# A change to a kernel

A Trainium2 kernel in Tile. Each change is traced through the code before it is run; then its result is given, and at the end why.

## The inputs

From the reference program:

~~~python
D_MODEL = 1024
BATCH = 1
SEQ = 512
DEPTH = 2
DEC_BATCH = 1
DEC_SEQ = 256
PAST_LEN = 128
HEAD_DIM = 64
A_WIDTH = D_MODEL // 2
A_HEADS = A_WIDTH // HEAD_DIM
B_WIDTH = D_MODEL - A_WIDTH
IN_AB = 3 * A_WIDTH + 3 * B_WIDTH
DILATED_BRANCHES = ((128, 1), (512, 4), (2048, 16))
CONV_WIDTH = 3
ROPE_THETA = 500000.0
ROPE_DIM = HEAD_DIM // 4
RWKV_HEAD = 64
RWKV_HEADS = D_MODEL // RWKV_HEAD
DECAY_LORA = 64
AAA_LORA = 64
GATE_LORA = 128
GN_EPS = 64e-5
N_MEM = 256
CA_HEADS = 4
CA_HEAD_DIM = D_MODEL // CA_HEADS
FF_RAW = -(-8 * D_MODEL // 3)
D_FF = -(-FF_RAW // 256) * 256
N_EVEN = (DEPTH + 1) // 2
N_ODD = DEPTH // 2
RMS_EPS = 1e-6
NEG_INF = -1e30
kernel_name = 'hybrid_dilated_conv_rwkv7_encoder'
~~~

The reference program's inputs, by name, type and shape:

~~~text
x_prompt: float32 [1, 512, 1024]
x_sample: float32 [1, 256, 1024]
mem_prompt: float32 [1, 256, 1024]
mem_sample: float32 [1, 256, 1024]
norm_mix: float32 [2, 1024]
norm_cross: float32 [2, 1024]
norm_mem: float32 [2, 1024]
norm_ffn: float32 [2, 1024]
norm_final: float32 [1024]
ab_w_in: float32 [1, 1024, 3072]
ab_w_out: float32 [1, 1024, 1024]
ab_conv: float32 [1, 3, 512]
rw_mu: float32 [1, 6, 1024]
rw_wr: float32 [1, 1024, 1024]
rw_wk: float32 [1, 1024, 1024]
rw_wv: float32 [1, 1024, 1024]
rw_wo: float32 [1, 1024, 1024]
rw_w0: float32 [1, 2, 1024]
rw_w1: float32 [1, 2, 1024, 64]
rw_w2: float32 [1, 2, 64, 1024]
rw_a0: float32 [1, 2, 1024]
rw_a1: float32 [1, 2, 1024, 64]
rw_a2: float32 [1, 2, 64, 1024]
rw_g1: float32 [1, 1024, 128]
rw_g2: float32 [1, 128, 1024]
rw_kk: float32 [1, 1024]
rw_ka: float32 [1, 1024]
rw_rk: float32 [1, 16, 64]
rw_lnx_w: float32 [1, 1024]
rw_lnx_b: float32 [1, 1024]
ca_wq: float32 [2, 1024, 1024]
ca_wkv: float32 [2, 1024, 2048]
ca_wo: float32 [2, 1024, 1024]
ffn_wgu: float32 [2, 1024, 5632]
ffn_wdown: float32 [2, 2816, 1024]
~~~

## The kernel

This version passes the check below. Parts that the changes do not touch are left out, as marked.

~~~python
from contextlib import ExitStack, contextmanager
import concourse.bass as bass
import concourse.tile as tile
from concourse import mybir
from concourse.masks import make_identity
F32 = mybir.dt.float32
F32R = mybir.dt.float32r
I32 = mybir.dt.int32
AF = mybir.ActivationFunctionType
OP = mybir.AluOpType
AX = mybir.AxisListType
PSUM = bass.MemoryType.PSUM
D = 1024
KT = 8
SP, SS = 512, 256
T = SP + SS
SEQS = ((0, SP), (SP, T))
NMEM = 256
DFF = 2816
RMS_EPS = 1e-6
class Net:
    def __init__(self, ctx, tc, a, xs=None):
        self.ctx, self.tc, self.nc, self.a = ctx, tc, tc.nc, a
        nc = self.nc
        pool = lambda name, bufs=1, **kw: ctx.enter_context(tc.tile_pool(name=name, bufs=bufs, **kw))
        self.cst = pool("cst")
        self.tp = pool("tp", 2)
        self.open_x()
        with self.dense():
            self.consts()
    def big(self, name):
        pool, n = self.bigs
        return pool.tile([128, 12 * 65], F32, name=name, tag="t", bufs=n)[:, :T]
    def open_x(self):
        self.res = self.tc.tile_pool(name="res", bufs=1, side="right")
        pool = self.res.__enter__()
        self.x = [pool.tile([128, T], F32, name=f"x{m}") for m in range(KT)]
    def close_x(self):
        self.res.__exit__(None, None, None)
        self.x = None
    @contextmanager
    def dense(self):
        with ExitStack() as c:
            pool = lambda name, bufs=1, **kw: c.enter_context(self.tc.tile_pool(name=name, bufs=bufs, reuse_waits="tile", **kw))
            self.wp = pool("wp", 2)
            self.xsp = pool("xsp")
            self.nrm = pool("nrm")
            self.bigs = pool("bigs"), 6
            self.pmm = pool("pmm", 3, space=PSUM)
            self.psm = pool("psm", 2, space=PSUM)
            yield
    @contextmanager
    def phase(self, name="ph"):
        with self.tc.tile_pool(name=name, bufs=1, reuse_waits="tile") as p:
            old, self.ph = getattr(self, "ph", None), p
            yield p
            self.ph = old
    def consts(self):
        nc, a = self.nc, self.a
        self.ident = self.cst.tile([128, 128], F32, name="ident")
        make_identity(nc, self.ident)
        self.ones = self.cst.tile([128, 128], F32, name="ones")
        nc.vector.memset(self.ones, 1.0)
        rows, self.col = [], {}
# ... lines 65 to 76 left out
        self.par = self.cst.tile([128, n_rows], F32, name="par")
        for t0 in range(0, n_rows, 128):
            n = min(128, n_rows - t0)
            stage = self.tp.tile([128, 128], F32, name="pstage", bufs=1)
# ... lines 81 to 90 left out
            ps = self.psm.tile([128, 128], F32, name="sm")
            nc.tensor.transpose(ps[:, :n], stage[:n, :], self.ident[:n, :n])
            nc.vector.tensor_copy(self.par[:, t0:t0 + n], ps[:, :n])
    def p(self, name, i, m):
        c = self.col[name] + i * 8 + m
        return self.par[:, c:c + 1]
    def load_x(self, srcs):
        nc = self.nc
        for src, (s0, s1) in zip(srcs, SEQS):
            for t0 in range(s0, s1, 128):
                st = self.ph.tile([128, D], F32, name="xstage", bufs=3)
                nc.sync.dma_start(st, src[t0 - s0:t0 - s0 + 128, :])
                for h in range(2):
                    ps = self.psm.tile([128, 4, 128], F32, name="sm")
                    for i in range(4):
                        nc.tensor.transpose(ps[:, i, :], st[:, (4 * h + i) * 128:(4 * h + i + 1) * 128], self.ident)
                    for i in range(4):
                        nc.any.tensor_copy(self.x[4 * h + i][:, t0:t0 + 128], ps[:, i, :])
    def rsqrt(self, v, n, eps, scale):
        nc = self.nc
        w = self.tp.tile([128, 16], F32, name="rs_w")
        nc.vector.tensor_scalar(w[:, :n], v, scale, eps, op0=OP.mult, op1=OP.add)
        return self.rsqrt_of(w, n)
    def rsqrt_of(self, w, n):
        nc = self.nc
        y = self.tp.tile([128, 16], F32, name="rs_y")
        t = self.tp.tile([128, 16], F32, name="rs_t")
        b = self.tp.tile([128, 16], I32, name="rs_b")
        nc.vector.tensor_single_scalar(b[:, :n], w[:, :n].bitcast(I32), 1, op=OP.arith_shift_right)
        nc.vector.tensor_scalar(y[:, :n].bitcast(I32), b[:, :n], -1.0, float(0x5f3759df), op0=OP.mult, op1=OP.add)
        for _ in range(4):
            nc.vector.tensor_mul(t[:, :n], y[:, :n], y[:, :n])
            nc.vector.scalar_tensor_tensor(t[:, :n], t[:, :n], -0.5, w[:, :n], op0=OP.mult, op1=OP.mult)
            nc.vector.scalar_tensor_tensor(y[:, :n], t[:, :n], 1.5, y[:, :n], op0=OP.add, op1=OP.mult)
        return y
    def spread(self, y, n):
        nc = self.nc
        bc = self.big("bc").rearrange("p (t c) -> p t c", t=6)
        nc.vector.tensor_copy(bc[:, :n], y[:, :n].unsqueeze(2).to_broadcast([128, n, 128]))
        ps = self.pmm.tile([128, T], F32, name="mm")
        for t in range(n):
            nc.tensor.transpose(ps[:, t * 128:(t + 1) * 128], bc[:, t, :], self.ident)
        r = self.nrm.tile([128, T], F32, name="rstd", bufs=2)
        nc.scalar.copy(r[:, :n * 128], ps[:, :n * 128])
        return r
    def rstd(self, acc, n=6):
        nc = self.nc
        ps = self.psm.tile([128, 8], F32, name="sm")
        for t in range(n):
            nc.tensor.matmul(ps[:, t:t + 1], lhsT=acc[:, t * 128:(t + 1) * 128], rhs=self.ones[:, 0:1],
                             start=True, stop=True)
        return self.spread(self.rsqrt(ps[:, :n], n, RMS_EPS, 1.0 / D), n)
    def split(self, src, g=None, n=T, tag="xs", bufs=16):
        nc = self.nc
        pool = self.xsp if tag == "xs" else self.ph
        hi = pool.tile([128, T], F32R, name=tag, bufs=bufs)
        lo = pool.tile([128, T], F32R, name=tag, bufs=bufs)
        if g is None:
            nc.scalar.copy(hi[:, :n], src)
            nc.vector.tensor_sub(lo[:, :n], src, hi[:, :n].bitcast(F32))
        else:
            nc.scalar.activation(hi[:, :n], src, AF.Copy, scale=g)
            nc.vector.scalar_tensor_tensor(lo[:, :n], src, g, hi[:, :n].bitcast(F32), op0=OP.mult, op1=OP.subtract)
        return hi[:, :n], lo[:, :n]
    def norm_in(self, name, l):
        nc = self.nc
        out, acc = [], None
        for m in range(KT):
            out.append(self.split(self.x[m], self.p(name, l, m)))
            sq = self.big("sq")
            if acc is None:
                acc = self.nrm.tile([128, T], F32, name="acc", bufs=1)
# ... lines 163 to 167 left out
    def wcols(self, w, r0, nk, c0, n):
        nc = self.nc
        W = min(n, 2048 // nk // 128 * 128)
        cw = min(W, 1024 // nk // 128 * 128)
        for g0 in range(c0, c0 + n, W):
            g = min(W, c0 + n - g0)
            raw = self.wp.tile([128, nk, W], F32, name="wraw", bufs=2)
            nc.sync.dma_start(raw[:, :, :g], w[r0:r0 + nk * 128, g0:g0 + g].rearrange("(k p) c -> p k c", p=128))
            yield from self.wsplit(raw, nk, g, cw)
    def wsplit(self, raw, nk, g, cw):
        nc = self.nc
        for j in range(0, g, cw):
            m = min(cw, g - j)
            hi = self.wp.tile([128, nk, cw], F32R, name="whi", bufs=3)
            lo = self.wp.tile([128, nk, cw], F32R, name="wlo", bufs=3)
            nc.scalar.copy(hi[:, :, :m], raw[:, :, j:j + m])
            nc.vector.tensor_sub(lo[:, :, :m], raw[:, :, j:j + m], hi[:, :, :m].bitcast(F32))
            for i in range(0, m, 128):
                yield hi[:, :, i:i + 128], lo[:, :, i:i + 128]
    def mm(self, ps, w, xs, start=True, stop=True, seqs=SEQS):
        nc = self.nc
        hi, lo = w
        n = len(xs)
        for k in range(n):
            xh, xl = xs[k]
            wh, wl = hi[:, k, :], lo[:, k, :]
            for s0, s1 in seqs:
                nc.tensor.matmul(ps[:, s0:s1], lhsT=wh, rhs=xh[:, s0:s1], start=start and k == 0, stop=False)
                nc.tensor.matmul(ps[:, s0:s1], lhsT=wh, rhs=xl[:, s0:s1], start=False, stop=False)
                nc.tensor.matmul(ps[:, s0:s1], lhsT=wl, rhs=xh[:, s0:s1], start=False, stop=stop and k == n - 1)
    def ffn(self, l):
# ... lines 199 to 201 left out
        for h0, h1 in ((0, 8), (8, 16), (16, 22)):
            hid = []
            for j in range(h0, h1, 2):
                wg = self.wcols(gu, 0, 8, j * 128, 256)
                wu = self.wcols(gu, 0, 8, DFF + j * 128, 256)
                for i in range(2):
                    pg = self.pmm.tile([128, T], F32, name="mm")
# ... lines 209 to 213 left out
                    pu = self.pmm.tile([128, T], F32, name="mm")
# ... lines 215 to 220 left out
            for m, w in enumerate(self.wcols(dn, h0 * 128, h1 - h0, 0, D)):
                ps = self.pmm.tile([128, T], F32, name="mm")
                self.mm(ps, w, hid)
                nc.vector.tensor_add(self.x[m], self.x[m], ps)
    def mem_kv(self, l):
        nc, a = self.nc, self.a
        ss = self.tp.tile([128, 4], F32, name="mss")
        st = []
        for t in range(4):
            st.append(self.mst.tile([128, D], F32, name="mst", bufs=4))
            nc.sync.dma_start(st[t], a[("mem_prompt", "mem_sample")[t // 2]][(t % 2) * 128:(t % 2) * 128 + 128, :])
            sq = self.mst.tile([128, D], F32, name="msq", bufs=1)
# ... lines 233 to 237 left out
        for m in range(KT):
            ps = self.psm.tile([128, 512], F32, name="sm")
# ... lines 240 to 242 left out
        K = self.kv.tile([128, KT, 512], F32, name="K")
        V = self.kv.tile([128, 4, D], F32, name="V")
        for m, w in enumerate(self.wcols(a["ca_wkv"][l], 0, 8, 0, 2 * D)):
            ps = self.pmm.tile([128, T], F32, name="mm")
# ... lines 247 to 253 left out
            p2 = self.psm.tile([128, 4, 128], F32, name="sm")
# ... lines 255 to 258 left out
    def ca(self, l, kv):
        nc, a = self.nc, self.a
        K, V = kv
        xs, rstd = self.norm_in("norm_cross", l)
        wq = self.wcols(a["ca_wq"][l], 0, 8, 0, D)
        for h in range(4):
            q = []
            for i in range(2):
                ps = self.pmm.tile([128, T], F32, name="mm")
                self.mm(ps, next(wq), xs)
                q.append(self.ph.tile([128, T], F32, name="q", bufs=3))
                nc.vector.tensor_mul(q[i], ps, rstd)
            pT = self.ph.tile([128, 2, T], F32, name="pT", bufs=1)
            for t2 in range(3):
                s = t2 // 2
                ps = self.psm.tile([128, 2, NMEM], F32, name="sm")
# ... lines 275 to 279 left out
                mx = self.tp.tile([128, 2], F32, name="mx")
                nc.vector.reduce_max(mx, ps, axis=AX.X, negate=True)
                nc.vector.tensor_scalar_mul(mx, mx, 1.0 / 16)
                p = self.ph.tile([128, 2, NMEM], F32, name="p", bufs=2)
                den = self.tp.tile([128, 2], F32, name="den")
# ... lines 285 to 290 left out
                p2 = self.psm.tile([128, 2, 2, 128], F32, name="sm")
# ... lines 292 to 296 left out
            for c in range(2):
                ps = self.pmm.tile([128, T], F32, name="mm")
# ... lines 299 to 303 left out
            for m, w in enumerate(self.wcols(a["ca_wo"][l], h * 256, 2, 0, D)):
                ps = self.pmm.tile([128, T], F32, name="mm")
                self.mm(ps, w, o)
                nc.vector.tensor_add(self.x[m], self.x[m], ps)
    def mixer0_tables(self, pool):
        nc, a = self.nc, self.a
        BF = mybir.dt.bfloat16
        NS = 896
        self.rot = [pool.tile([128, T], F32, name=f"rot{i}") for i in range(2)]
# ... lines 313 to 315 left out
        self.cnt = pool.tile([128, NS], BF, name="cnt")
        self.mask = pool.tile([128, NS], BF, name="mask")
        ph = self.ph
        d = ph.tile([128, NS], I32, name="d")
        b = ph.tile([128, NS], I32, name="b")
        df = ph.tile([128, NS], F32, name="df")
        f = ph.tile([128, NS], F32, name="f")
        g = ph.tile([128, NS], F32, name="g2")
# ... lines 324 to 339 left out
    def mixer0(self):
# ... lines 341 to 345 left out
        def proj(col, scale=1.0, tag="t", bufs=6):
            ps = self.pmm.tile([128, T], F32, name="mm")
            self.mm(ps, next(self.wcols(w_in, 0, 8, col, 128)), xs)
            z = self.big("z") if tag == "t" else self.ph.tile([128, T], F32, name="z", tag=tag, bufs=bufs)
            nc.vector.scalar_tensor_tensor(z, ps, scale, rstd, op0=OP.mult, op1=OP.mult)
            return z
        def rotary(z):
            r = self.big("r")
            nc.vector.stream_shuffle(r, z, shuf)
            nc.vector.tensor_mul(r, r, rot[1])
            nc.gpsimd.tensor_mul(z, z, rot[0])
            nc.vector.tensor_add(z, z, r)
            return z
        for p in range(4):
# ... lines 360 to 362 left out
            V = self.ph.tile([128, 6, 128], F32, name="V0", bufs=2)
            for h in range(2):
                ps = self.psm.tile([128, 3, 128], F32, name="sm")
# ... lines 366 to 368 left out
            py = self.pmm.tile([128, T], F32, name="mm")
            for h in range(2):
                hs = slice(64 * h, 64 * h + 64)
                pts = [self.ph.tile([128, 4, 512], F32, name="pT0", bufs=1), self.ph.tile([128, 2, 256], F32, name="pT1", bufs=1)]
                for s, (s0, s1) in enumerate(SEQS):
                    n = s1 - s0
                    pT = pts[s]
                    for t in range(n // 128):
                        off = 384 - 128 * t
                        ps = self.psm.tile([128, 512], F32, name="sm")
                        nc.tensor.matmul(ps[:, :n], lhsT=q[hs, s0 + t * 128:s0 + t * 128 + 128], rhs=k[hs, s0:s1],
                                         start=True, stop=True)
                        e = self.ph.tile([128, 512], F32, name="e", bufs=3)
                        mx = self.tp.tile([128, 1], F32, name="mx0")
# ... lines 383 to 385 left out
                        den = self.tp.tile([128, 1], F32, name="den0")
# ... lines 387 to 390 left out
                        p2 = self.psm.tile([128, 4, 128], F32, name="sm")
# ... lines 392 to 400 left out
            U = self.ph.tile([128, T + 4], F32, name="U")
# ... lines 402 to 416 left out
            for m in range(KT):
                ps = self.pmm.tile([128, T], F32, name="mm")
# ... lines 419 to 421 left out
    def cw(self, j, p):
        c = self.col["ab_conv"] + 4 * j + p
        return self.par[:, c:c + 1]
    def mixer1_tables(self, c):
        nc = self.nc
        v = c.tile([128, 128], F32, name="cmp")
        nc.gpsimd.iota(v, pattern=[[1, 128]], base=0, channel_multiplier=-1, allow_small_or_imprecise_dtypes=True)
        self.tri = c.tile([128, 2, 128], F32, name="tri")
# ... lines 430 to 436 left out
        self.blk = c.tile([128, 128], F32, name="blk")
# ... lines 438 to 440 left out
        self.fold = c.tile([128, 64], F32, name="fold")
# ... lines 442 to 444 left out
        self.head0 = c.tile([128, 12, 64], mybir.dt.bfloat16, name="head0")
# ... lines 446 to 448 left out
        self.ka = c.tile([128, 2, 8], F32, name="ka2")
        nc.vector.tensor_scalar(self.ka[:, 0, :], self.par[:, k0:k0 + 8], 0.5, None, op0=OP.mult)
        nc.vector.tensor_scalar(self.ka[:, 1, :], self.par[:, k0:k0 + 8], -0.5, 1.0, op0=OP.mult, op1=OP.add)
        self.half = c.tile([128, 4, 8], F32, name="half")
# ... lines 453 to 456 left out
    def mixer1_proj(self, dram, lora):
# ... lines 458 to 460 left out
        for m in range(KT):
            sq = self.big("sq")
            xsave.append(dram.tile([128, T], F32, name=f"xsave{m}"))
            nc.sync.dma_start(xsave[m], self.x[m])
            if acc is None:
                acc = self.nrm.tile([128, T], F32, name="acc", bufs=1)
# ... lines 467 to 472 left out
        for m in range(KT):
            z = self.ph.tile([128, T + 4], F32, name=f"xn{m}")
# ... lines 475 to 485 left out
        def mixed(i):
            out = []
            for m in range(KT):
                t = self.big("xi")
                for j, (s0, s1) in enumerate(SEQS):
                    o = 1 + 2 * j
                    nc.vector.scalar_tensor_tensor(t[:, s0:s1], self.x[m][:, s0:s1], self.p("rw_mu", i, m),
                                                   xn[m][:, s0 + o:s1 + o], op0=OP.mult, op1=OP.add)
                out.append(self.split(t))
            return out
        def first(w, i):
            raw = self.wp.tile([128, KT, 128], F32, name="wraw", bufs=2)
            if len(w.shape) == 3:
                for d in range(2):
                    nc.sync.dma_start(raw[:, :, 64 * d:64 * d + 64], w[d].rearrange("(k p) c -> p k c", p=128))
            else:
                nc.sync.dma_start(raw, w.rearrange("(k p) c -> p k c", p=128))
            ps = self.pmm.tile([128, T], F32, name="mm")
            self.mm(ps, next(self.wsplit(raw, KT, 128, 128)), mixed(i))
            return ps
        L = [lora.tile([128, T], F32, name=f"l{n}") for n in "wag"]
        nc.scalar.activation(L[2], first(a["rw_g1"][0], 5), AF.Tanh, scale=0.5)
        nc.vector.tensor_scalar(L[2], L[2], 0.5, 0.5, op0=OP.mult, op1=OP.add)
# ... lines 509 to 511 left out
        for n, i, w in (("v", 3, "rw_wv"), ("k", 2, "rw_wk"), ("r", 0, "rw_wr")):
            xs = mixed(i)
            for m, wc in enumerate(self.wcols(a[w][0], 0, 8, 0, D)):
                ps = self.pmm.tile([128, T], F32, name="mm")
# ... lines 516 to 518 left out
                rkv[n, m] = dram.tile([128, T], F32, name=f"{n}{m}")
                nc.sync.dma_start(rkv[n, m], t)
        return xsave, L, rkv
    def head_rsqrt(self, sq, eps, scale, clamp=None):
        nc = self.nc
        ps = self.psm.tile([128, 6, 2], F32, name="sm")
        for t in range(6):
            nc.tensor.matmul(ps[:, t, :], lhsT=sq[:, t * 128:(t + 1) * 128], rhs=self.blk[:, 0:128:64],
                             start=True, stop=True)
        w = self.tp.tile([128, 16], F32, name="rs_w")
        f = ps.rearrange("p t h -> p (t h)")
        if clamp is None:
            nc.vector.tensor_scalar(w[:, :12], f, scale, eps, op0=OP.mult, op1=OP.add)
        else:
            nc.vector.tensor_scalar(w[:, :12], f, clamp, None, op0=OP.max)
        y = self.rsqrt_of(w, 12)
        bc = self.big("bc2").rearrange("p (t h c) -> p t h c", t=6, h=2)
        nc.vector.tensor_copy(bc, y[:, :12].rearrange("p (t h) -> p t h", h=2).unsqueeze(3).to_broadcast([128, 6, 2, 64]))
        out = self.pmm.tile([128, T], F32, name="mm")
        for t in range(6):
            nc.tensor.transpose(out[:, t * 128:(t + 1) * 128], bc[:, t].rearrange("p h c -> p (h c)"), self.ident)
        return out
    def mixer1_scan(self, L, rkv, zs):
        nc, a, ph = self.nc, self.a, self.ph
        KAPPA = 0.6065306597126334
        NC_ = 12
        self.bigs = ph, 8
        t6 = self.big
        c12 = lambda t: t.rearrange("p (c t) -> p c t", c=NC_)
        flat = lambda t: t.rearrange("p a t -> p (a t)")
        lohi = [slice(0, 64), slice(64, 128)]
        steps = [(s, s + 4) if s < 8 else (s, s - 8) for s in range(NC_)]
        X_ = [ph.tile([128, 24, 64], F32, name=f"Xinv{i}") for i in range(2)]
        XL = ph.tile([128, 32, 32], F32, name="XL")
        nc.vector.memset(XL, 0.0)
        for X in X_:
            nc.vector.memset(X, 0.0)
        for p in range(KT):
            io = {}
            for n in ("k", "r"):
                io[n] = ph.tile([128, T], F32, name="io" + n, bufs=1)
                nc.sync.dma_start(io[n], rkv[n, p])
            k, r = io["k"], io["r"]
            v2 = ph.tile([128, NC_, 2, 64], F32, name="v2", bufs=2)
            v = v2[:, :, 1, :]
            nc.sync.dma_start(v, c12(rkv["v", p]))
            w2 = ph.tile([128, 3, 128], F32, name="w2r", bufs=2)
            cs = slice(128 * p, 128 * p + 128)
            for i, n in enumerate(("rw_w2", "rw_a2")):
                for d in range(2):
                    nc.sync.dma_start(w2[64 * d:64 * d + 64, i, :], a[n][0, d][:, cs])
            nc.sync.dma_start(w2[:, 2, :], a["rw_g2"][0][:, cs])
            nc.scalar.copy(v2[:, 0:8, 0, :], v[:, 0:8, :][:, ::-1, ::-1])
            nc.scalar.copy(v2[:, 8:12, 0, :], v[:, 8:12, :][:, ::-1, ::-1])
            kk = t6("kk")
            nc.scalar.activation(kk, k, AF.Copy, scale=self.p("rw_kk", 0, p))
            sq = t6("kksq")
            nc.scalar.activation(sq, kk, AF.Square)
            rn = self.head_rsqrt(sq, 0.0, 1.0, 1e-24)
            nkk = t6("nkk")
            nc.vector.scalar_tensor_tensor(nkk, kk, -1.0, rn, op0=OP.mult, op1=OP.mult)
            AR, BK = [], []
            dec = ph.tile([128, 2, NC_], F32, name="dec", bufs=2)
            ks = None
            for d in range(2):
                rows = lohi[d]
                def second(i):
                    ps = self.pmm.tile([128, T], F32, name="mm")
                    for s0, s1 in SEQS:
                        nc.tensor.matmul(ps[:, s0:s1], lhsT=w2[rows, i, :], rhs=L[i][rows, s0:s1], start=True, stop=True)
                    th = t6("th")
                    nc.scalar.activation(th[:, ::-1] if d else th, ps, AF.Tanh, scale=0.5, bias=self.half[:, 2 * i + d, p:p + 1])
                    return th
                rv = (lambda t: t[:, ::-1]) if d else (lambda t: t)
                sg = second(0)
                nc.vector.tensor_scalar(sg, sg, 0.5, 0.5, op0=OP.mult, op1=OP.add)
                cu = t6("cu")
                nc.vector.tensor_tensor_scan(cu, self.head0.rearrange("p c t -> p (c t)"), sg, 0.0, OP.mult, OP.add)
                E = ph.tile([128, NC_ * 65], F32, name="E", tag="t", bufs=8).rearrange("p (c t) -> p c t", c=NC_)
                nc.vector.memset(E[:, :, 0:1], 1.0)
                nc.scalar.activation(E[:, :, 1:65], c12(cu), AF.Exp, scale=-KAPPA)
                Ei = t6("Ei")
                nc.scalar.activation(Ei, cu, AF.Exp, scale=KAPPA)
                nc.vector.tensor_copy(dec[:, d, :], E[:, :, 64])
                ar = ph.tile([128, NC_, 2, 64], F32, name=f"ar{d}", bufs=2)
                bk = ph.tile([128, NC_, 2, 64], F32, name=f"bk{d}", bufs=1)
                nc.gpsimd.tensor_mul(ar[:, :, d, :], c12(rv(nkk)), E[:, :, 0:64])
                nc.gpsimd.tensor_mul(ar[:, :, 1 - d, :], c12(rv(r)), E[:, :, 1:65])
                th = second(1)
                ka = t6("kka")
                nc.vector.scalar_tensor_tensor(ka, th, 1.0, rv(nkk), op0=OP.add, op1=OP.mult)
                nc.vector.scalar_tensor_tensor(bk[:, :, d, :], c12(ka), -0.5, c12(Ei), op0=OP.mult, op1=OP.mult)
# ... lines 611 to 617 left out
                AR.append(ar)
                BK.append(bk)
            nc.gpsimd.tensor_mul(ks, ks, r)
            rk = self.tp.tile([128, 128], F32, name="rk")
            nc.vector.tensor_scalar_mul(rk, self.blk, self.p("rw_rk", 0, p))
            ps = self.pmm.tile([128, T], F32, name="mm")
            for s0, s1 in SEQS:
                nc.tensor.matmul(ps[:, s0:s1], lhsT=rk, rhs=ks[:, s0:s1], start=True, stop=True)
            bv = ph.tile([128, T], F32, name="bv", bufs=2)
            nc.vector.tensor_mul(c12(bv), c12(ps), v)
            Gp = ph.tile([128, 8, 2, 2, 128], F32, name="Gp", bufs=2)
            Gs = ph.tile([128, 4, 2, 2, 128], F32, name="Gs", bufs=1)
            G = [Gp[:, s] for s in range(8)] + [Gs[:, s] for s in range(4)]
            for s, cd in enumerate(steps):
                for h in range(2):
                    ps = self.pg.tile([128, 2, 128], F32, name="pg")
                    for d in range(2):
                        nc.tensor.matmul(ps[:, d, :], lhsT=flat(BK[d][lohi[h], cd[d]]), rhs=flat(AR[d][lohi[h], cd[d]]),
                                         start=True, stop=True)
                    nc.vector.tensor_mul(G[s][:, h], ps, self.tri)
            for q in range(4):
                d, f = q // 2, (q % 2) * 32
                qs = slice(32 * q, 32 * q + 32)
                for g, u, n in ((Gp, 0, 8), (Gs, 16, 4)):
                    nc.scalar.copy(XL[qs, u:u + 2 * n, :].rearrange("p (s h) i -> p s h i", h=2),
                                   g[qs, :, :, d, 64 * d + f:64 * d + f + 32])
            BT = []
            for d in range(2):
                nc.gpsimd.tensor_mul(BK[d].rearrange("p c a t -> p c (a t)"), BK[d].rearrange("p c a t -> p c (a t)"),
                                     dec[:, d, :].unsqueeze(2).to_broadcast([128, NC_, 128]))
            for s, cd in enumerate(steps):
                ps = self.psm.tile([128, 2, 128], F32, name="sm")
                for d in range(2):
                    nc.tensor.transpose(ps[:, d, :], flat(BK[d][:, cd[d]]), self.ident)
                bt = ph.tile([128, 2, 128], F32, name="BT", bufs=16)
                nc.scalar.copy(bt, ps)
                BT.append(bt)
            ln = ph.tile([128, 32, 32], F32, name="lane", bufs=1)
            nc.vector.transpose(ln, XL.rearrange("p u i -> p i u"))
            tmp = ph.tile([128, 256], F32, name="lt2", bufs=1)
            for j in range(1, 31):
                n = 31 - j
                m = tmp[:, :n * j].rearrange("p (i c) -> p i c", c=j)
                nc.vector.tensor_mul(m, ln[:, j + 1:, j:j + 1].to_broadcast([128, n, j]), ln[:, j:j + 1, 0:j].to_broadcast([128, n, j]))
                nc.vector.tensor_add(ln[:, j + 1:, 0:j], ln[:, j + 1:, 0:j], m)
            nc.vector.memset(ln.rearrange("p i j -> p (i j)")[:, 0:1024:33], 1.0)
            X = X_[p % 2]
            X1 = ph.tile([128, 32, 32], F32, name="X1", bufs=1)
            xt = XL
            nc.vector.transpose(xt.rearrange("p u i -> p i u"), ln)
            nc.vector.transpose(X1.rearrange("p u j -> p j u"), ln.rearrange("p i j -> p j i"))
            for q in range(4):
                qs, f = slice(32 * q, 32 * q + 32), (q % 2) * 32
                nc.vector.tensor_copy(X[qs, :, f:f + 32], xt[qs, 0:24, :])
            Y = ln[:, 0:24, :]
            quart = lambda d, i: slice(64 * d + 32 * i, 64 * d + 32 * i + 32)
            ps = self.pmm.tile([128, 24, 32], F32, name="mm")
            for s in range(NC_):
                for d in range(2):
                    for h in range(2):
                        nc.tensor.matmul(ps[quart(d, 1), 2 * s + h, :], lhsT=G[s][quart(d, 0), h, d, quart(d, 1)],
                                         rhs=X1[quart(d, 0), 2 * s + h, :], start=True, stop=True,
                                         tile_position=(64 * d, 64 * d + 32))
            for d in range(2):
                nc.scalar.copy(Y[quart(d, 1)], ps[quart(d, 1)])
            ps = self.pmm.tile([128, 24, 32], F32, name="mm")
            for s in range(NC_):
                for d in range(2):
                    for h in range(2):
                        nc.tensor.matmul(ps[quart(d, 0), 2 * s + h, :], lhsT=Y[quart(d, 1), 2 * s + h, :],
                                         rhs=xt[quart(d, 1), 2 * s + h, :], start=True, stop=True,
# ... lines 689 to 691 left out
            yt = ph.tile([128, NC_, 128], F32, name="yt", bufs=1)
            order = [(q, i) for i in range(8) for q in ((0, 1) if i < 4 else (0,))]
            st = [None, None]
            for q, i in order:
                s = i + 8 * q
                cd = steps[s]
                g, bt = G[s], BT[s]
                uv = ph.tile([128, 2, 128], F32, name="UV", bufs=4)
                ps = self.psm.tile([128, 128], F32, name="sm")
# ... lines 701 to 703 left out
                last = i == (7, 3)[q]
                S0 = st[q]
                C = self.pc.tile([128, 512], F32, name="C")
                P = C[:, 0:256].rearrange("p (d v) -> p d v", d=2)
                U = C[:, 256:384]
                Sp = C[:, 384:512].rearrange("p (d v) -> p d v", d=2)
                def mm(o, lhsT, rhs, start=False):
                    nc.tensor.matmul(o, lhsT=lhsT, rhs=rhs, start=start, stop=False, skip_group_check=True)
                for d in range(2):
                    for h in range(2):
                        mm(P[lohi[d], d, lohi[h]], g[lohi[1 - d], h, d, lohi[d]], uv[lohi[1 - d], d, lohi[h]], h == 0)
# ... lines 715 to 717 left out
                R = ph.tile([128, 128], F32, name="R", bufs=3)
# ... lines 719 to 725 left out
                if not last:
# ... lines 727 to 729 left out
                    S1 = ph.tile([128, 2, 128], F32, name="S", bufs=4)
# ... lines 731 to 740 left out
                for d in range(2):
                    for h in range(2):
                        mm(P[lohi[1 - d], d, lohi[h]], g[:, h, d, lohi[1 - d]], uv[:, d, lohi[h]])
# ... lines 744 to 746 left out
            ps = self.pmm.tile([128, T], F32, name="mm")
# ... lines 748 to 751 left out
            ps = self.pmm.tile([128, T], F32, name="mm")
# ... lines 753 to 757 left out
            rn = self.head_rsqrt(sq, 64e-5, 1.0 / 64)
# ... lines 759 to 761 left out
            ps = self.pmm.tile([128, T], F32, name="mm")
# ... lines 763 to 766 left out
    def mixer1_out(self, xsave, zs):
        nc = self.nc
        z = []
        for m in range(KT):
            t = self.big("zt")
            nc.sync.dma_start(t, zs[m])
            z.append(self.split(t))
        for m in range(KT):
            nc.sync.dma_start(self.x[m], xsave[m])
        for m, w in enumerate(self.wcols(self.a["rw_wo"][0], 0, 8, 0, D)):
            ps = self.pmm.tile([128, T], F32, name="mm")
            self.mm(ps, w, z)
            nc.vector.tensor_add(self.x[m], self.x[m], ps)
    def mixer1(self):
        tc = self.tc
        with tc.tile_pool(name="spill", bufs=1, space=bass.MemoryType.DRAM) as dram:
            zs = [dram.tile([128, T], F32, name=f"zs{m}") for m in range(KT)]
            with tc.tile_pool(name="lora", bufs=1) as lora:
# ... lines 785 to 788 left out
                with ExitStack() as c:
                    pool = lambda name, bufs: c.enter_context(tc.tile_pool(name=name, bufs=bufs, space=PSUM, reuse_waits="tile"))
# ... lines 791 to 796 left out
    def final_norm(self):
        nc = self.nc
        acc = self.nrm.tile([128, T], F32, name="acc", bufs=1)
# ... lines 800 to 809 left out
    def store_x(self, outs):
        nc = self.nc
        for out, (s0, s1) in zip(outs, SEQS):
            for t0 in range(s0, s1, 128):
                st = self.ph.tile([128, D], F32, name="xstage", bufs=3)
                for h in range(2):
                    ps = self.psm.tile([128, 4, 128], F32, name="sm")
                    for i in range(4):
                        nc.tensor.transpose(ps[:, i, :], self.x[4 * h + i][:, t0:t0 + 128], self.ident)
                    nc.any.tensor_copy(st[:, h * 512:(h + 1) * 512], ps)
                nc.sync.dma_start(out[t0 - s0:t0 - s0 + 128, :], st)
def go(n, xs, ys, subs, final=False):
    with n.dense(), n.phase():
        n.load_x(xs)
    for l, sub in subs:
        if sub == "mix" and l == 0:
            with n.dense(), n.tc.tile_pool(name="m0c", bufs=1) as m0c:
                with n.phase():
                    n.mixer0_tables(m0c)
                with n.phase():
                    n.mixer0()
        elif sub == "mix":
            n.mixer1()
        elif sub == "ca":
            with n.dense(), n.tc.tile_pool(name="kv", bufs=1) as n.kv:
                with n.tc.tile_pool(name="mst", bufs=1) as n.mst:
                    kv = n.mem_kv(l)
                with n.phase():
                    n.ca(l, kv)
        elif sub == "ffn":
            with n.dense(), n.phase():
                n.ffn(l)
    with n.dense(), n.phase():
        if final:
            n.final_norm()
        n.store_x(ys)
    n.close_x()
def shape_constants():
    import numpy as np
    inv = (np.float32(500000.0) ** (np.float32(-2.0) * np.arange(8, dtype=np.float32) / np.float32(16))).astype(np.float32)
    ang = inv[:, None] * np.arange(SP, dtype=np.float32)[None, :]
    rot = np.zeros((2, 128, SP), np.float32)
    rot[0] = 1.0
    for h in (0, 64):
        rot[0, h:h + 8] = rot[0, h + 8:h + 16] = np.cos(ang)
        rot[1, h:h + 8] = -np.sin(ang)
        rot[1, h + 8:h + 16] = np.sin(ang)
    return {"rot": rot}
ALL = ((0, "mix"), (0, "ca"), (0, "ffn"), (1, "mix"), (1, "ca"), (1, "ffn"))
def kernel(**inputs):
# ... lines 860 to 864 left out
    for name, v in list(inputs.items()) + list(shape_constants().items()):
        v = np.ascontiguousarray(v)
        arrays[f"in_{name}_dram"] = v
        ap = nc.dram_tensor(f"in_{name}_dram", v.shape, mybir.dt.from_np(v.dtype), kind="ExternalInput").ap()
        a[name] = ap[0] if name[:2] in ("x_", "me") else ap
    ys = [nc.dram_tensor(f"out_{i}_dram", (1, n, D), F32, kind="ExternalOutput").ap() for i, n in enumerate((SP, SS))]
# ... lines 871 to 875 left out
~~~

## The check

Each version is built for the chip and then run in the instruction-level simulator with its race detector on. The run must end, and the outputs must be finite and agree with the reference within bounds. A version can fail by a data race, a semaphore race, a deadlock, NaN or inf, wrong values, a read of memory that it has not written, or a refusal by the build. The simulator fills memory that was never written with NaN and refuses most reads of bytes that still belong to an earlier tile. Tile gives a tile its slot at its first write; tiles of one tag take their slots in the order in which the code first writes them, while other ready work may be reordered; a deadlock over slots is found when the kernel is built.

## Change 1, to the kernel above

~~~diff
--- before.py
+++ after.py
@@ -547,13 +547,14 @@
         c12 = lambda t: t.rearrange("p (c t) -> p c t", c=NC_)
         flat = lambda t: t.rearrange("p a t -> p (a t)")
         lohi = [slice(0, 64), slice(64, 128)]
+        quart = lambda d, i: slice(64 * d + 32 * i, 64 * d + 32 * i + 32)
         steps = [(s, s + 4) if s < 8 else (s, s - 8) for s in range(NC_)]
-        X_ = [ph.tile([128, 24, 64], F32, name=f"Xinv{i}") for i in range(2)]
+        X_ = [ph.tile([128, 24, 64], F32, name=f"Xinv{i}") for i in range(1)]
         XL = ph.tile([128, 32, 32], F32, name="XL")
         nc.vector.memset(XL, 0.0)
         for X in X_:
             nc.vector.memset(X, 0.0)
-        for p in range(KT):
+        def prep(p, o):
             io = {}
             for n in ("k", "r"):
                 io[n] = ph.tile([128, T], F32, name="io" + n, bufs=1)
@@ -568,43 +569,47 @@
                 for d in range(2):
                     nc.sync.dma_start(w2[64 * d:64 * d + 64, i, :], a[n][0, d][:, cs])
             nc.sync.dma_start(w2[:, 2, :], a["rw_g2"][0][:, cs])
-            nc.scalar.copy(v2[:, 0:8, 0, :], v[:, 0:8, :][:, ::-1, ::-1])
-            nc.scalar.copy(v2[:, 8:12, 0, :], v[:, 8:12, :][:, ::-1, ::-1])
             kk = t6("kk")
             nc.scalar.activation(kk, k, AF.Copy, scale=self.p("rw_kk", 0, p))
             sq = t6("kksq")
             nc.scalar.activation(sq, kk, AF.Square)
-            rn = self.head_rsqrt(sq, 0.0, 1.0, 1e-24)
-            nkk = t6("nkk")
-            nc.vector.scalar_tensor_tensor(nkk, kk, -1.0, rn, op0=OP.mult, op1=OP.mult)
+            yield
             AR, BK = [], []
             dec = ph.tile([128, 2, NC_], F32, name="dec", bufs=2)
+            o.update(AR=AR, BK=BK, dec=dec, v2=v2, w2=w2)
             ks = None
+            def second(i, d):
+                rows = lohi[d]
+                ps = self.pmm.tile([128, T], F32, name="mm")
+                for s0, s1 in SEQS:
+                    nc.tensor.matmul(ps[:, s0:s1], lhsT=w2[rows, i, :], rhs=L[i][rows, s0:s1], start=True, stop=True)
+                th = t6("th")
+                nc.scalar.activation(th[:, ::-1] if d else th, ps, AF.Tanh, scale=0.5, bias=self.half[:, 2 * i + d, p:p + 1])
+                return th
             for d in range(2):
-                rows = lohi[d]
-                def second(i):
-                    ps = self.pmm.tile([128, T], F32, name="mm")
-                    for s0, s1 in SEQS:
-                        nc.tensor.matmul(ps[:, s0:s1], lhsT=w2[rows, i, :], rhs=L[i][rows, s0:s1], start=True, stop=True)
-                    th = t6("th")
-                    nc.scalar.activation(th[:, ::-1] if d else th, ps, AF.Tanh, scale=0.5, bias=self.half[:, 2 * i + d, p:p + 1])
-                    return th
                 rv = (lambda t: t[:, ::-1]) if d else (lambda t: t)
-                sg = second(0)
+                sg = second(0, d)
                 nc.vector.tensor_scalar(sg, sg, 0.5, 0.5, op0=OP.mult, op1=OP.add)
                 cu = t6("cu")
                 nc.vector.tensor_tensor_scan(cu, self.head0.rearrange("p c t -> p (c t)"), sg, 0.0, OP.mult, OP.add)
+                yield
                 E = ph.tile([128, NC_ * 65], F32, name="E", tag="t", bufs=8).rearrange("p (c t) -> p c t", c=NC_)
                 nc.vector.memset(E[:, :, 0:1], 1.0)
                 nc.scalar.activation(E[:, :, 1:65], c12(cu), AF.Exp, scale=-KAPPA)
                 Ei = t6("Ei")
                 nc.scalar.activation(Ei, cu, AF.Exp, scale=KAPPA)
                 nc.vector.tensor_copy(dec[:, d, :], E[:, :, 64])
+                if d == 0:
+                    rn = self.head_rsqrt(sq, 0.0, 1.0, 1e-24)
+                    nkk = kk
+                    nc.vector.scalar_tensor_tensor(nkk, kk, -1.0, rn, op0=OP.mult, op1=OP.mult)
+                yield
                 ar = ph.tile([128, NC_, 2, 64], F32, name=f"ar{d}", bufs=2)
-                bk = ph.tile([128, NC_, 2, 64], F32, name=f"bk{d}", bufs=1)
+                bk = ph.tile([128, NC_, 2, 64], F32, name=f"bk{d}", bufs=2)
                 nc.gpsimd.tensor_mul(ar[:, :, d, :], c12(rv(nkk)), E[:, :, 0:64])
                 nc.gpsimd.tensor_mul(ar[:, :, 1 - d, :], c12(rv(r)), E[:, :, 1:65])
-                th = second(1)
+                th = second(1, d)
+                yield
                 ka = t6("kka")
                 nc.vector.scalar_tensor_tensor(ka, th, 1.0, rv(nkk), op0=OP.add, op1=OP.mult)
                 nc.vector.scalar_tensor_tensor(bk[:, :, d, :], c12(ka), -0.5, c12(Ei), op0=OP.mult, op1=OP.mult)
@@ -617,6 +622,7 @@
                     nc.gpsimd.tensor_add(ks, ks, th[:, ::-1])
                 AR.append(ar)
                 BK.append(bk)
+                yield
             nc.gpsimd.tensor_mul(ks, ks, r)
             rk = self.tp.tile([128, 128], F32, name="rk")
             nc.vector.tensor_scalar_mul(rk, self.blk, self.p("rw_rk", 0, p))
@@ -625,93 +631,115 @@
                 nc.tensor.matmul(ps[:, s0:s1], lhsT=rk, rhs=ks[:, s0:s1], start=True, stop=True)
             bv = ph.tile([128, T], F32, name="bv", bufs=2)
             nc.vector.tensor_mul(c12(bv), c12(ps), v)
-            Gp = ph.tile([128, 8, 2, 2, 128], F32, name="Gp", bufs=2)
-            Gs = ph.tile([128, 4, 2, 2, 128], F32, name="Gs", bufs=1)
-            G = [Gp[:, s] for s in range(8)] + [Gs[:, s] for s in range(4)]
+            o["bv"] = bv
+            yield
+            o["G"] = G = ph.tile([128, NC_, 2, 2, 128], F32, name="G", bufs=2)
             for s, cd in enumerate(steps):
                 for h in range(2):
                     ps = self.pg.tile([128, 2, 128], F32, name="pg")
                     for d in range(2):
                         nc.tensor.matmul(ps[:, d, :], lhsT=flat(BK[d][lohi[h], cd[d]]), rhs=flat(AR[d][lohi[h], cd[d]]),
                                          start=True, stop=True)
-                    nc.vector.tensor_mul(G[s][:, h], ps, self.tri)
+                    nc.vector.tensor_mul(G[:, s, h], ps, self.tri)
+                if s % 2:
+                    yield
             for q in range(4):
                 d, f = q // 2, (q % 2) * 32
                 qs = slice(32 * q, 32 * q + 32)
-                for g, u, n in ((Gp, 0, 8), (Gs, 16, 4)):
-                    nc.scalar.copy(XL[qs, u:u + 2 * n, :].rearrange("p (s h) i -> p s h i", h=2),
-                                   g[qs, :, :, d, 64 * d + f:64 * d + f + 32])
-            BT = []
+                nc.scalar.copy(XL[qs, 0:24, :].rearrange("p (s h) i -> p s h i", h=2),
+                               G[qs, :, :, d, 64 * d + f:64 * d + f + 32])
+            nc.scalar.copy(v2[:, 0:8, 0, :], v[:, 0:8, :][:, ::-1, ::-1])
+            nc.scalar.copy(v2[:, 8:12, 0, :], v[:, 8:12, :][:, ::-1, ::-1])
             for d in range(2):
                 nc.gpsimd.tensor_mul(BK[d].rearrange("p c a t -> p c (a t)"), BK[d].rearrange("p c a t -> p c (a t)"),
                                      dec[:, d, :].unsqueeze(2).to_broadcast([128, NC_, 128]))
-            for s, cd in enumerate(steps):
-                ps = self.psm.tile([128, 2, 128], F32, name="sm")
-                for d in range(2):
-                    nc.tensor.transpose(ps[:, d, :], flat(BK[d][:, cd[d]]), self.ident)
-                bt = ph.tile([128, 2, 128], F32, name="BT", bufs=16)
-                nc.scalar.copy(bt, ps)
-                BT.append(bt)
+            yield
+        def inverse(p, o):
             ln = ph.tile([128, 32, 32], F32, name="lane", bufs=1)
+            o["ln"] = ln
             nc.vector.transpose(ln, XL.rearrange("p u i -> p i u"))
             tmp = ph.tile([128, 256], F32, name="lt2", bufs=1)
+            yield
             for j in range(1, 31):
                 n = 31 - j
                 m = tmp[:, :n * j].rearrange("p (i c) -> p i c", c=j)
                 nc.vector.tensor_mul(m, ln[:, j + 1:, j:j + 1].to_broadcast([128, n, j]), ln[:, j:j + 1, 0:j].to_broadcast([128, n, j]))
                 nc.vector.tensor_add(ln[:, j + 1:, 0:j], ln[:, j + 1:, 0:j], m)
+                if j % 2:
+                    yield
             nc.vector.memset(ln.rearrange("p i j -> p (i j)")[:, 0:1024:33], 1.0)
-            X = X_[p % 2]
-            X1 = ph.tile([128, 32, 32], F32, name="X1", bufs=1)
-            xt = XL
-            nc.vector.transpose(xt.rearrange("p u i -> p i u"), ln)
+            X1 = o["X1"] = ph.tile([128, 32, 32], F32, name="X1", bufs=1)
+            nc.vector.transpose(XL.rearrange("p u i -> p i u"), ln)
             nc.vector.transpose(X1.rearrange("p u j -> p j u"), ln.rearrange("p i j -> p j i"))
+            yield
+        def merge(p, o):
+            ln, X1, G = o["ln"], o["X1"], o["G"]
+            X = o["X"] = X_[0]
             for q in range(4):
                 qs, f = slice(32 * q, 32 * q + 32), (q % 2) * 32
-                nc.vector.tensor_copy(X[qs, :, f:f + 32], xt[qs, 0:24, :])
+                nc.vector.tensor_copy(X[qs, :, f:f + 32], XL[qs, 0:24, :])
             Y = ln[:, 0:24, :]
-            quart = lambda d, i: slice(64 * d + 32 * i, 64 * d + 32 * i + 32)
             ps = self.pmm.tile([128, 24, 32], F32, name="mm")
             for s in range(NC_):
                 for d in range(2):
                     for h in range(2):
-                        nc.tensor.matmul(ps[quart(d, 1), 2 * s + h, :], lhsT=G[s][quart(d, 0), h, d, quart(d, 1)],
+                        nc.tensor.matmul(ps[quart(d, 1), 2 * s + h, :], lhsT=G[quart(d, 0), s, h, d, quart(d, 1)],
                                          rhs=X1[quart(d, 0), 2 * s + h, :], start=True, stop=True,
                                          tile_position=(64 * d, 64 * d + 32))
             for d in range(2):
                 nc.scalar.copy(Y[quart(d, 1)], ps[quart(d, 1)])
+            yield
             ps = self.pmm.tile([128, 24, 32], F32, name="mm")
             for s in range(NC_):
                 for d in range(2):
                     for h in range(2):
                         nc.tensor.matmul(ps[quart(d, 0), 2 * s + h, :], lhsT=Y[quart(d, 1), 2 * s + h, :],
-                                         rhs=xt[quart(d, 1), 2 * s + h, :], start=True, stop=True,
+                                         rhs=XL[quart(d, 1), 2 * s + h, :], start=True, stop=True,
                                          tile_position=(64 * d + 32, 64 * d))
             for d in range(2):
                 nc.scalar.copy(X[quart(d, 0), :, 32:64], ps[quart(d, 0)])
-            yt = ph.tile([128, NC_, 128], F32, name="yt", bufs=1)
+            yield
+        def chain(p, o):
+            G, X, AR, BK, dec, v2 = o["G"], o["X"], o["AR"], o["BK"], o["dec"], o["v2"]
+            yt = o["yt"] = ph.tile([128, NC_, 128], F32, name="yt", bufs=1)
             order = [(q, i) for i in range(8) for q in ((0, 1) if i < 4 else (0,))]
             st = [None, None]
-            for q, i in order:
+            def mm(o, lhsT, rhs, start=False):
+                nc.tensor.matmul(o, lhsT=lhsT, rhs=rhs, start=start, stop=False, skip_group_check=True)
+            def ahead(q, i):
                 s = i + 8 * q
                 cd = steps[s]
-                g, bt = G[s], BT[s]
+                last = i == (7, 3)[q]
+                bt = None
+                if not last:
+                    ps = self.psm.tile([128, 2, 128], F32, name="sm")
+                    for d in range(2):
+                        nc.tensor.transpose(ps[:, d, :], flat(BK[d][:, cd[d]]), self.ident)
+                    bt = ph.tile([128, 2, 128], F32, name="BT", bufs=4)
+                    nc.scalar.copy(bt, ps)
                 uv = ph.tile([128, 2, 128], F32, name="UV", bufs=4)
                 ps = self.psm.tile([128, 128], F32, name="sm")
                 nc.tensor.transpose(ps, flat(v2[:, s]), self.ident)
                 for d in range(2):
                     nc.scalar.copy(uv[lohi[1 - d], d, :], ps[lohi[1 - d], :])
+                return bt, uv
+            nxt = ahead(*order[0])
+            for n, (q, i) in enumerate(order):
+                s = i + 8 * q
+                cd = steps[s]
+                bt, uv = nxt
+                if n + 1 < len(order):
+                    nxt = ahead(*order[n + 1])
+                yield
                 last = i == (7, 3)[q]
                 S0 = st[q]
                 C = self.pc.tile([128, 512], F32, name="C")
                 P = C[:, 0:256].rearrange("p (d v) -> p d v", d=2)
                 U = C[:, 256:384]
                 Sp = C[:, 384:512].rearrange("p (d v) -> p d v", d=2)
-                def mm(o, lhsT, rhs, start=False):
-                    nc.tensor.matmul(o, lhsT=lhsT, rhs=rhs, start=start, stop=False, skip_group_check=True)
                 for d in range(2):
                     for h in range(2):
-                        mm(P[lohi[d], d, lohi[h]], g[lohi[1 - d], h, d, lohi[d]], uv[lohi[1 - d], d, lohi[h]], h == 0)
+                        mm(P[lohi[d], d, lohi[h]], G[lohi[1 - d], s, h, d, lohi[d]], uv[lohi[1 - d], d, lohi[h]], h == 0)
                 if S0 is not None:
                     for d in range(2):
                         mm(P[:, d, :], flat(AR[d][:, cd[d]]), S0[:, d, :])
@@ -740,30 +768,48 @@
                     st[q] = S1
                 for d in range(2):
                     for h in range(2):
-                        mm(P[lohi[1 - d], d, lohi[h]], g[:, h, d, lohi[1 - d]], uv[:, d, lohi[h]])
+                        mm(P[lohi[1 - d], d, lohi[h]], G[:, s, h, d, lohi[1 - d]], uv[:, d, lohi[h]])
                 for d in range(2):
                     nat = cd[0] if d == 0 else 11 - cd[1]
                     nc.scalar.copy(yt[lohi[1 - d], nat, :], P[lohi[1 - d], d, :])
+                yield
+        def tail(p, o):
+            yt, w2, bv = o["yt"], o["w2"], o["bv"]
             ps = self.pmm.tile([128, T], F32, name="mm")
             for c in range(NC_):
                 nc.tensor.matmul(ps[:, 64 * c:64 * c + 64], lhsT=yt[:, c, :], rhs=self.fold, start=True, stop=True)
             y = t6("y")
             nc.scalar.copy(y, ps)
+            yield
             ps = self.pmm.tile([128, T], F32, name="mm")
             for s0, s1 in SEQS:
                 nc.tensor.matmul(ps[:, s0:s1], lhsT=self.blk, rhs=y[:, s0:s1], start=True, stop=True)
             nc.vector.scalar_tensor_tensor(y, ps, -1.0 / 64, y, op0=OP.mult, op1=OP.add)
             sq = t6("ysq")
             nc.scalar.activation(sq, y, AF.Square)
+            yield
             rn = self.head_rsqrt(sq, 64e-5, 1.0 / 64)
             nc.vector.tensor_mul(y, y, rn)
             nc.scalar.activation(y, y, AF.Identity, scale=self.p("rw_lnx_w", 0, p), bias=self.p("rw_lnx_b", 0, p))
             nc.gpsimd.tensor_add(y, y, bv)
+            yield
             ps = self.pmm.tile([128, T], F32, name="mm")
             for s0, s1 in SEQS:
                 nc.tensor.matmul(ps[:, s0:s1], lhsT=w2[:, 2, :], rhs=L[2][:, s0:s1], start=True, stop=True)
             nc.vector.tensor_mul(y, y, ps)
             nc.sync.dma_start(zs[p], y)
+            yield
+        st = [{} for _ in range(KT)]
+        weave(prep(0, st[0]))
+        weave(inverse(0, st[0]))
+        weave(merge(0, st[0]), prep(1, st[1]))
+        for p in range(KT):
+            more = [inverse(p + 1, st[p + 1])] if p + 1 < KT else []
+            weave(chain(p, st[p]), *more)
+            more = [merge(p + 1, st[p + 1])] if p + 1 < KT else []
+            if p + 2 < KT:
+                more.append(prep(p + 2, st[p + 2]))
+            weave(*more, tail(p, st[p]))
     def mixer1_out(self, xsave, zs):
         nc = self.nc
         z = []
@@ -818,6 +864,10 @@
                         nc.tensor.transpose(ps[:, i, :], self.x[4 * h + i][:, t0:t0 + 128], self.ident)
                     nc.any.tensor_copy(st[:, h * 512:(h + 1) * 512], ps)
                 nc.sync.dma_start(out[t0 - s0:t0 - s0 + 128, :], st)
+def weave(*parts):
+    parts = list(parts)
+    while parts:
+        parts = [g for g in parts if next(g, True) is None]
 def go(n, xs, ys, subs, final=False):
     with n.dense(), n.phase():
         n.load_x(xs)
~~~

### Trace

1. The diff, hunk by hunk.
- Setup: `quart` moves up. `X_` goes from 2 tiles to 1. The `p` loop body becomes the generator `prep(p, o)`.
- Prep front: `yield`s are added. `second` takes `d`. `nkk` becomes an alias of `kk`. `head_rsqrt` moves into the `d == 0` pass. `bk{d}` goes from 1 buffer to 2. `io`, `v2` and `w2` keep their buffer counts.
- Prep end: `Gp`/`Gs` become one `G` tile `[128, 12, 2, 2, 128]` with 2 buffers. The XL copy runs over 24 rows at once. The reversed `v2` copies come late.
- `inverse`, `merge`, `chain` and `tail` become generators that use `ln`, `X1`, `XL`, `X_[0]`, BT (16 to 4), UV, `yt`, pool `pc` and tag `mm`.
- Driver: the parts are interleaved by `weave`, a new function.

2. `weave`: `parts = [g for g in parts if next(g, True) is None]`. A bare `yield` gives None and keeps the part. Exhaustion gives True and drops it. Each round advances every part by one segment in list order.

Driver order: prep(0); inverse(0); merge(0) with prep(1); chain(0) with inverse(1); merge(1) with prep(2) and tail(0); chain(1) with inverse(2); and so on. At p=7 there is chain(7), then tail(7).

3. Space. Changes in bytes per partition:
- `bk`: 2 tags of 12·2·64·4 = 6144, one more buffer each, +12288.
- `G`: 49152 against 2·16384 + 8192 = 40960, +8192.
- `X_`: −6144.
- BT: 12·1024, −12288.
- Net: +2048.

The printed scan tiles:
- tag `t` 24960, X 6144, XL 4096, io 6144, `v2` 12288, `w2r` 3072, `dec` 192
- `ar` 24576, `bk` 24576, `bv` 6144, `G` 49152
- lane 4096, `lt2` 1024, `X1` 4096, `yt` 6144
- BT 4096, UV 4096, R 1536, S 4096

These sum to 190528. `lora` adds 9216 and the tables about 4032, giving 203776. `cst` and `tp` add a few KiB more. The Trainium skill's SBUF page gives about 208 KiB usable, which is 212992. `par`'s size, `mixer1`'s pool lines and any unseen tile prevent an exact total. The printed tiles fit.

4. Indexing of `G`. The old `G[s][rows, h, d, cols]` becomes `G[rows, s, h, d, cols]`, and all printed uses match. The XL copy reads `G[qs, :, :, d, 64*d+f:...]`, shape [32, 12, 2, 32], into 24 rows split as (12, 2). The old 0..15 and 16..23 rows are covered. `G[:, s, h]` is [128, 2, 128], like `ps` and `tri`.

5. Is XL overwritten too early? prep(2) writes XL only after its twelve-step G loop. merge(1) reads it in rounds 1 and 2 (`X[qs...]` copy, then `rhs=XL[...]`). inverse(1) has already finished. XL is one tile with tracked dependencies, so the order holds. X has one buffer: merge(1) writes it after every chain(0) read in program order, and its zero blocks are never written. `ln` and `X1` have one buffer each: inverse(1) takes them after merge(0) is done with both.

6. `nkk = kk` is in place on the same access pattern, and `kksq` was taken from `kk` a segment earlier, in code order. `sq` lives until `head_rsqrt`. The lines between `bk` and the `ks` add are left out, so whether they read `kk` is not guessed.

7. Tag `t`, 8 slots, for merge(1)+prep(2)+tail(0), in order of first write:
- Round 1: kk, kksq, y.
- Round 2: th, cu, ysq.
- Round 3: E, Ei, bc2, then tail's bc2.

At tail's bc2 at most kk, kksq, y, ysq, E, Ei, bc2 and the new one are live, which is 8. th and cu have had their last readers earlier in code. Must slots rotate strictly? In the old code `nkk` was fourth and d=1's `cu` came eight first writes later, with `nkk` still needed. Slots therefore come from whatever is free, and this tag closes.

8. Two-buffer tags across parts when prep(2) starts. Buffers of p=0 and p=1 are both occupied.
- `ar`, `bk`, `dec`, `v2`, `G` of p=0: last readers are in prep(0), merge(0) and chain(0), all before prep(2) in code. They close.
- `bv`: prep(2) writes it after both d passes. tail(0) reads bv(0) in its third segment, so it closes.
- `w2r`: w2(0) is stored by `o.update(... w2=w2)` and read by tail(0) in `lhsT=w2[:, 2, :]`, after three yields, that is in round 4. w2(1) is still owed to tail(1). prep(2) writes w2(2) in round 1 through `nc.sync.dma_start(w2[64 * d:64 * d + 64, i, :], ...)`.

The declaration `name="w2r", bufs=2` lies outside every hunk, so there are two slots for three live tiles.

9. Can w2(2) simply wait for tail(0)? Waiting alone is harmless if the round 4 matmul can run first. Tag `mm` decides, in code order of first writes:
- Round 1: merge(1) takes one `mm`; prep(2) takes none; tail(0) takes one for the fold.
- Round 2: merge(1) takes one. prep(2) calls `second(0, 0)`, whose `mm` tile is first written by `lhsT=w2[rows, 0, :]`, which is w2(2). tail(0) then takes one for `self.blk`.
- Round 3: `head_rsqrt` of prep(2), then `head_rsqrt` of tail(0).
- Round 4: `second(1, 0)` of prep(2), again reading w2(2). Then tail(0)'s `ps`, the one that reads w2(0).

Tiles of one tag are first written in code order, so tail(0)'s round 4 `mm` tile cannot be first written before the round 2 `mm` tile of `second(0, 0)`. That tile's first write needs the DMA into w2(2), which needs the slot of w2(0). The slot of w2(0) is freed only after tail(0)'s round 4 matmul. This is a closed cycle.

10. Could more `mm` buffers open it? The count of `pmm` in this phase is in left-out lines, but the cycle is about the order of first writes in the tag, so a free bank does not help. Could w2(1)'s slot serve? Its last reader is tail(1), which comes later still. Did the old code have the cycle? There `w2` of p was read at the end of iteration p, before iteration p+2 began, so two buffers were enough. Earlier stages of the new code are clean: prep(0) and prep(1) take the two slots with nothing waiting.

11. The remaining places, briefly. `ahead` keeps at most two BT and two UV tiles in use, within 4 each. `bt` is None only on the last step of each q, and its readers appear to sit in the partly left-out `if not last` block. C in pool `pc`, and the `sm`, `pg` and `mm` tiles, are drained inside the segment that fills them in the printed lines. GpSimd operands are all in SBUF.

12. Weighing. The space total has some slack in what is printed, and the index changes agree. The `w2r` cycle at merge(1)+prep(2)+tail(0) depends on no timing, since slots and first-write order alone create it, and it is met when the slots are assigned at build time. The forecast is a deadlock over the two `w2r` slots and the `mm` order.

Verdict before the run: it deadlocks (chance of passing: 4 in 100).

### Result

The version deadlocked.

~~~text
DeadlockException: Deadlock detected!
Tile w2r_12690 (needed by I-12691, InstDMACopy from kernel.py::570) is waiting for a slot of tag 'w2r' (without tag= or offset=, a tile's tag is its name) of pool 'ph' (bufs=2); all of that tag's slots are held by w2r_11486, w2r_11833.
Tile iok_13605 (needed by I-13606, InstDMACopy from kernel.py::561) is waiting for a slot of tag 'iok' (without tag= or offset=, a tile's tag is its name) of pool 'ph' (bufs=1); all of that tag's slots are held by iok_12684.
Tile ior_13607 (needed by I-13608, InstDMACopy from kernel.py::561) is waiting for a slot of tag 'ior' (without tag= or offset=, a tile's tag is its name) of pool 'ph' (bufs=1); all of that tag's slots are held by ior_12686.
Tile rk_14754 (needed by I-14755, InstTensorScalarPtr from kernel.py::628) is waiting for a slot of tag 'rk' (without tag= or offset=, a tile's tag is its name) of pool 'tp' (bufs=2); all of that tag's slots are held by rk_12912, rk_13833.
Tile v2_13609 (needed by I-13610, InstDMACopy from kernel.py::565) is waiting for a slot of tag 'v2' (without tag= or offset=, a tile's tag is its name) of pool 'ph' (bufs=2); all of that tag's slots are held by v2_11831, v2_12688.
If the tiles on a line above must be live at the same time, raise bufs= for their tag or give some of them another tag.
  line 921, in kernel: with tile.TileContext(nc) as tc, ExitStack() as ctx:
~~~

## Trying a fix

Steps 8 and 9 of the trace found this fault. The message's w2r_12690 is w2(2), whose write at line 570 waits, while w2r_11486 and w2r_11833 are w2(0) and w2(1). The iok, ior, v2 and rk lines belong to later iterations queued behind it.

~~~diff
--- before.py
+++ after.py
@@ -564,10 +564,9 @@
             v = v2[:, :, 1, :]
             nc.sync.dma_start(v, c12(rkv["v", p]))
-            w2 = ph.tile([128, 3, 128], F32, name="w2r", bufs=2)
+            w2 = ph.tile([128, 2, 128], F32, name="w2r", bufs=2)
             cs = slice(128 * p, 128 * p + 128)
             for i, n in enumerate(("rw_w2", "rw_a2")):
                 for d in range(2):
                     nc.sync.dma_start(w2[64 * d:64 * d + 64, i, :], a[n][0, d][:, cs])
-            nc.sync.dma_start(w2[:, 2, :], a["rw_g2"][0][:, cs])
             kk = t6("kk")
             nc.scalar.activation(kk, k, AF.Copy, scale=self.p("rw_kk", 0, p))
@@ -577,5 +576,5 @@
             AR, BK = [], []
             dec = ph.tile([128, 2, NC_], F32, name="dec", bufs=2)
-            o.update(AR=AR, BK=BK, dec=dec, v2=v2, w2=w2)
+            o.update(AR=AR, BK=BK, dec=dec, v2=v2)
             ks = None
             def second(i, d):
@@ -775,5 +774,7 @@
                 yield
         def tail(p, o):
-            yt, w2, bv = o["yt"], o["w2"], o["bv"]
+            yt, bv = o["yt"], o["bv"]
+            g2 = ph.tile([128, 128], F32, name="g2r", bufs=2)
+            nc.sync.dma_start(g2, a["rw_g2"][0][:, 128 * p:128 * p + 128])
             ps = self.pmm.tile([128, T], F32, name="mm")
             for c in range(NC_):
@@ -796,5 +797,5 @@
             ps = self.pmm.tile([128, T], F32, name="mm")
             for s0, s1 in SEQS:
-                nc.tensor.matmul(ps[:, s0:s1], lhsT=w2[:, 2, :], rhs=L[2][:, s0:s1], start=True, stop=True)
+                nc.tensor.matmul(ps[:, s0:s1], lhsT=g2, rhs=L[2][:, s0:s1], start=True, stop=True)
             nc.vector.tensor_mul(y, y, ps)
             nc.sync.dma_start(zs[p], y)
~~~

The last reader of w2(p) is now second(1, 1) in prep(p), before prep(p+2), so its two slots suffice. The tile g2r is written and read inside one tail, so it owes nothing to a later part. Space stays equal: 2·1024 + 2·512 = 3072 bytes, the old 2·1536. The remaining risk is a second fault hidden by this one, in tag t, in a left-out line or in the SBUF total, whose check may come after the slot assignment. Chance of passing: 80 in 100.

The patched version passed the check.

The run confirms that both `w2r` slots now free in time and that no second fault showed in the check; the patched version was not run on a chip. The patch cures the fault. It gives up the early load of the `rw_g2` columns: the code now loads them in the tail that reads them. `bv` is also carried from prep to tail, but its two slots suffice. The hunks were tested only together.

## Why change 1 failed

The rule, from the stated check, is that tiles of one tag are first written in code order, so a slot's last reader cannot run early when its own output tile comes later in its tag than a tile that needs that slot. The message names only the `w2r` side, so the `mm` link comes from the code. Before the change, each `w2` was fully used within its own iteration.

On a chip. The build stops while the instructions are being ordered, so no program exists and nothing reaches a chip.

The trace in hindsight. The forecast was right. Step 9 decided it, on the count in step 8 of three live `w2r` tiles against two slots. Step 6 places `kksq` a segment before the in-place write; two `yield`s lie between them, so it is two segments, and the order it relies on is the same. The byte sums recount to 190528 and 203776, and the net growth to 2048. Step 7's "eight first writes later" rests on lines left out after `bk`, and step 3's total on unseen tiles, the size of `par` and the pools. The patched version takes the same space as the failing one. Its pass settles that the space fits and that the `G` indices, the `nkk = kk` alias and the single `X_` give values within the bounds in the simulator.

To carry over. When a serial loop is cut into interleaved generators, count for each tag how many iterations' tiles are live from the first write to the last reader. Where they outnumber the slots, check whether the last reader that would free a slot itself waits on work that needs that slot. It may wait through its data, or, as here, because its own output tile comes in its tag's first-write order after a tile that depends on the new slot.
